# A change to a kernel

A Trainium2 kernel in raw Bass. Each change is traced through the code before it is run; then its result is given, and at the end why.

## The inputs

From the reference program:

~~~python
D_MODEL = 1024
BATCH = 1
SEQ = 512
DEPTH = 1
CHUNK = 64
D_SHORT = D_MODEL
D_CONF = D_MODEL
SHORT_K = 3
CONF_K = 31
D_FF = -(-8 * D_MODEL // (3 * 256)) * 256
N_MOD = 6
EPS = 1e-6
LN_EPS = 1e-5
SPLITS = (D_SHORT, 2 * D_SHORT, 3 * D_SHORT,
          3 * D_SHORT + D_CONF, 3 * D_SHORT + 2 * D_CONF,
          3 * D_SHORT + 2 * D_CONF + D_MODEL)
D_IN = 3 * D_SHORT + 2 * D_CONF + 2 * D_MODEL
DEPTH_2 = 2
N_A_LAYERS = DEPTH_2 // 2
N_B_LAYERS = DEPTH_2 - N_A_LAYERS
GDN_HEADS = 8
GDN_DK = 128
GDN_DV = 128
GDN_QK_WIDTH = GDN_HEADS * GDN_DK
GDN_V_WIDTH = GDN_HEADS * GDN_DV
GDN_CONV = 4
GDN_CHUNK = 64
GDN_IN_WIDTH = 2 * GDN_QK_WIDTH + 2 * GDN_V_WIDTH + 2 * GDN_HEADS
FOX_HEADS = 16
FOX_HD = 64
FOX_WIDTH = FOX_HEADS * FOX_HD
FOX_QBLOCK = 128
KV_WIDTH = 2 * FOX_WIDTH + FOX_HEADS
D_FF_2 = int(math.ceil(8 * D_MODEL / 3 / 256) * 256)
RMS_EPS = 1e-6
_drawn_inputs = setup_inputs
def setup_inputs(seed=0):
    out = dict(first_inputs(seed))
    for name, value in second_inputs(seed + 1).items():
        if name != "x":
            out[name + "_2"] = value
    return out
def setup_inputs(seed=0):
    import zlib
    import numpy as np
    out = dict(_drawn_inputs(seed))
    spreads = {}
    factors = {'conv_conf_b': 6.405, 'conf_ln_g': 4.876, 'conf_ln_b': 8.0}
    for name, (base, spread) in spreads.items():
        noise = np.random.default_rng([zlib.crc32(name.encode()), seed]).standard_normal(out[name].shape)
        drawn = base * np.exp(spread * noise) if base else spread * noise
        out[name] = __import__('jax').numpy.asarray(drawn.astype(out[name].dtype))
    for name, factor in factors.items():
        out[name] = (out[name] * factor).astype(out[name].dtype)
    return out
~~~

## The kernel

This version passes the check below. Parts that the changes do not touch are left out, as marked.

~~~python
from contextlib import ExitStack, contextmanager
import concourse.bass as bass
import numpy as np
from concourse import mybir
F32 = mybir.dt.float32
F32R = mybir.dt.float32r
BF16 = mybir.dt.bfloat16
ACT = mybir.ActivationFunctionType
ALU = mybir.AluOpType
P = 128
D = 1024
T = 512
KT = D // P
DFF = 2816
FT = DFF // P
RING = 4
AHEAD = RING
UNIT = 8 * P
SHORT_K, CONF_K = 3, 31
ADA_COLS = 256
# ... lines 21 to 26 stand in the diff
          ("kv_norm_2", 8), ("gdn_conv_2", 24 * 4), ("gdn_out_norm_2", 1)]
PCOL, _n = {}, 0
for _name, _w in PARAMS:
    PCOL[_name] = _n
    _n += _w
NPARAM = _n
PHASES = [("conf_in", 16), ("short_in", 24), ("mix_a", 16), ("gate_b", 8), ("conf_out", 8), ("w_o", 8),
          ("ffn_in", 2 * FT), ("ffn_out", FT),
          ("gdn_qkv", 24), ("gdn_z", 8), ("gdn_out", 8), ("ffn_in_a", 2 * FT), ("ffn_out_a", FT),
          ("fox_k", 8), ("fox_v", 8), ("fox_q", 8), ("fox_o", 8), ("ffn_in_b", 2 * FT), ("ffn_out_b", FT)]
FIRST, _n = {}, 0
for _name, _w in PHASES:
    FIRST[_name] = _n
# ... lines 40 to 45 left out
XR, _n = {}, 0
for _name, _w in INPUTS:
    XR[_name] = _n
# ... lines 49 to 57 left out
class Steps:
    def __init__(self, eng, sem):
        self.eng, self.sem, self.n, self.i, self.per = eng, sem, 0, None, 0
# ... lines 61 to 70 left out
    def step(self, ins):
        ins.then_inc(self.sem, 1)
        self.n += 1
        return self.value()
    def after(self, mark):
        if mark is not None:
            self.eng.wait_ge(self.sem, mark)
    def wait(self):
        self.eng.wait_ge(self.sem, self.value())
    def seq(self, ins):
        self.step(ins)
        self.wait()
def program(nc, xT, params, weights, ada, small_w, rows, consts, out):
    ctx = ExitStack()
    with ctx:
        def at(name, where, shape, dt=F32):
            return nc.alloc_sbuf_tensor_at(name, shape, dt, offset=where)
        place = [-(-nc.sbuf_base // 32) * 32]
        def sb(name, shape, dt=F32):
            t = at(name, place[0], shape, dt)
            place[0] += -(-int(np.prod(shape[1:])) * 4 // 32) * 32
            return t
# ... lines 93 to 95 left out
        X = sb("X", [P, KT, T])
# ... lines 97 to 99 left out
        par = sb("par", [P, NPARAM])
        mod = sb("mod", [P, 48])
        gain = sb("gain", [P, 2, KT])
        silu_c = sb("silu_c", [P, KT])
        ones = sb("ones", [P, P])
        eps6 = sb("eps6", [P, 1])
        eps5 = sb("eps5", [P, 1])
        spare = sb("spare", [P, 24])
        joint_gain = sb("joint_gain", [P, KT])
        total = sb("total", [P, T])
        square = sb("square", [P, T])
        rstd = sb("rstd", [P, T])
# ... lines 112 to 118 stand in the diff
        small_lo = sb("small_lo", [P, 2, KT, 16], F32R)
        row = sb("row", [P, 32])
        tok = sb("tok", [P, 16, NCH * HEADS])
        BIG = place[0]
        assert BIG + BIG_BYTES <= nc.sbuf_usable_end, (BIG, nc.sbuf_usable_end)
        f_hi = at("f_hi", BIG, [P, FT, T], F32R)
        f_lo = at("f_lo", BIG + FT * T * 4, [P, FT, T], F32R)
        U = at("U", BIG, [P, KT, CONF_K - 1 + T])
        UC = at("UC", BIG + 17344, [P, KT, T])
        y_hi = at("y_hi", BIG + 33728, [P, KT, T], F32R)
        y_lo = at("y_lo", BIG + 50112, [P, KT, T], F32R)
        ada_w = at("ada_w", BIG + 66496, [P, ADA_BUFS, KT, ADA_COLS])
        gate = at("gate", BIG + 66496, [P, KT, T])
# ... lines 132 to 162 left out
        def pcol(name, j):
            return par[:, PCOL[name] + j:PCOL[name] + j + 1]
        bank = [ctx.enter_context(nc.psum_tensor(f"bank{b}", [P, T], F32)) for b in range(8)]
        stat = bank[7]
        ada_ps = bank[6]
        def sem(name):
            return ctx.enter_context(nc.semaphore(name))
        raw_landed = [sem(f"raw_landed{s}") for s in range(RING)]
        w_rounded = sem("w_rounded")
        w_split = sem("w_split")
        w_used = sem("w_used")
        bank_free = sem("bank_free")
# ... lines 175 to 180 stand in the diff
        rstd_ready = sem("rstd_ready")
        silu_c_ready = sem("silu_c_ready")
        ada_landed = [sem(f"ada_landed{s}") for s in range(ADA_BUFS)]
        ada_sum_ready = sem("ada_sum_ready")
        ada_ps_ready = sem("ada_ps_ready")
        gain_ready = sem("gain_ready")
        ln_scaled = sem("ln_scaled")
        ln_silu = sem("ln_silu")
# ... lines 189 to 240 left out
        out_stored = sem("out_stored")
        block = ctx.enter_context(nc.Block())
        @block.sync
        def _(sp):
            def load(s, u, wait):
                if wait is not None:
# ... lines 247 to 256 stand in the diff
            for u in range(UNITS // RING * RING, UNITS):
                load(u % RING, u, u - RING + 1)
            for n in range(4):
                sp.wait_ge(out_ready, 2 * n + 2)
                sp.dma_start(out.rearrange("(k p) t -> p k t", p=P)[:, 2 * n:2 * n + 2, :], X[:, 2 * n:2 * n + 2, :]
                             ).then_inc(out_stored, 16)
            sp.wait_ge(out_stored, 64)
        @block.gpsimd
        def _(pool):
            def low(s, u1):
                pool.wait_ge(w_rounded, u1)
                nc.gpsimd.tensor_tensor(w_lo[:, s, :], raw[:, s, :], w_hi[:, s, :].bitcast(F32),
                                        ALU.subtract).then_inc(w_split, 1)
# ... lines 270 to 275 left out
        def _(act):
            st = Steps(act, act_steps)
            def round_unit(u, i=None, per=0):
                if u + (0 if i is None else per) >= UNITS + per * (i is not None):
                    return
                s = u % RING
                if i is None:
                    landed, free = 16 * (u // RING + 1), u - RING + 1
                else:
                    landed, free = i * (16 * per // RING) + 16 * (u // RING + 1), i * per + (u - RING + 1)
                act.wait_ge(raw_landed[s], landed)
                if u >= RING or i is not None:
                    act.wait_ge(w_used, free)
                nc.scalar.activation(w_hi[:, s, :], raw[:, s, :], ACT.Copy).then_inc(w_rounded, 1)
            def rstd_of(n, scale, eps):
                act.wait_ge(stat_ready, n)
                st.seq(nc.scalar.activation(rstd[:], stat[:], ACT.Ln, bias=eps[:], scale=scale))
                nc.scalar.activation(rstd[:], rstd[:], ACT.Exp, scale=-0.5).then_inc(rstd_ready, 1)
# ... lines 294 to 303 left out
            def round_units(phase):
                u0 = FIRST[phase]
                n = min(COUNT[phase], UNITS - AHEAD - u0)
                with act.Fori(0, n // RING) as i:
                    for j in range(RING):
                        round_unit(u0 + j + AHEAD, i, RING)
                for u in range(u0 + n // RING * RING, u0 + n):
                    round_unit(u + AHEAD)
# ... lines 312 to 336 left out
            def gate_pairs_scaled(phase):
                u0 = FIRST[phase]
                pair0 = 0 if phase == "ffn_in_a" else FT
                with act.Fori(0, COUNT[phase] // 4) as i:
                    for j in range(4):
                        if j % 2 == 0:
                            act.wait_ge(a_scaled, i * 2 + (pair0 + j // 2 + 1))
# ... lines 344 to 363 stand in the diff
            u0 = FIRST["short_in"]
            with act.Fori(0, 2) as i:
                for j in range(12):
                    if j % 3 == 0:
                        act.wait_ge(w_used, i * 12 + (u0 + j + 1))
                        act.wait_ge(bank_free, i * 12 + (u0 + j + 2))
                        nc.scalar.activation(act_out[:, (j // 3) % 2, :], bank[(u0 + j) % RING][:], ACT.Copy
                                             ).then_inc(gated, 1)
                    round_unit(u0 + j + AHEAD, i, 12)
            u0 = FIRST["mix_a"]
            for j in range(16):
                load_ada(ADA_FIRST + j)
                if j % 2 == 1:
                    act.wait_ge(w_used, u0 + j + 1)
                    act.wait_ge(bank_free, u0 + j // 2 * 2 + 2)
# ... lines 379 to 392 stand in the diff
            gate_pairs("ffn_in", ACT.Silu, 0)
            def last_tiles(m0):
                for m in range(m0, m0 + 4):
                    act.wait_ge(x_new, m + 1)
                    nc.scalar.activation(x_hi[:, m, :], X[:, m, :], ACT.Copy, scale=joint_gain[:, m:m + 1]
                                         ).then_inc(hi_ready, 1)
# ... lines 399 to 404 left out
            act.wait_ge(stat_ready, 5)
            st.seq(nc.scalar.activation(act_out[:, 0, :], stat[:], ACT.Ln, bias=eps6[:], scale=1.0 / D))
            nc.scalar.activation(act_out[:, 0, :], act_out[:, 0, :], ACT.Exp, scale=-0.5).then_inc(rstd_ready, 1)
            act.dma_start(small_raw[:], small_w).then_inc(inputs_landed, 16)
            act.dma_start(row[:], rows.partition_broadcast(P).rearrange("p a b -> p (a b)")).then_inc(inputs_landed, 16)
            act.wait_ge(rstd_joined, 1)
            st.seq(nc.scalar.activation(tmp[:], tmp[:], ACT.Ln, bias=eps6[:], scale=1.0 / D))
            nc.scalar.activation(tmp[:], tmp[:], ACT.Exp, scale=-0.5).then_inc(rstd_ready, 1)
            u0 = FIRST["gdn_qkv"]
            with act.Fori(0, 6) as i:
                for j in range(4):
# ... lines 416 to 418 left out
                    nc.scalar.activation(t, t, ACT.Silu).then_inc(silu_out, 1)
# ... lines 420 to 510 left out
            for s in range(STEPS + 2):
                h, b = s // QB, s % QB
                if s < STEPS:
# ... lines 514 to 517 left out
                    nc.scalar.activation(prob[s % 2][:, 0:(b + 1) * P], score[s % 2][:, 0:(b + 1) * P], ACT.Exp,
                                         scale=-1.0, bias=q[:, 0:1], accum_out=q[:, 1:2]).then_inc(exp_done, 1)
# ... lines 520 to 529 left out
        def _(pe):
# ... lines 531 to 535 left out
            def unit(u, hi, lo, ready, i=None, per=0):
# ... lines 537 to 540 left out
                for k in range(KT):
                    if ready is not None:
                        pe.wait_ge(x_ready, ready + k + 1)
                    last = product(bank[s][:], s, k, hi, lo, k, k == 0, k == KT - 1)
                last.then_inc(w_used, 1)
            def units(phase, hi, lo, ready, sums=()):
                u0, done = FIRST[phase], 0
                if ready is not None:
                    done = RING
                    for k in range(KT):
                        pe.wait_ge(x_ready, ready + k + 1)
                        for j in range(RING):
# ... lines 553 to 556 left out
                            last = product(bank[u % RING][:], u % RING, k, hi, lo, k, k == 0, k == KT - 1)
# ... lines 558 to 565 left out
            def small(which):
                for c in range(NCH):
                    for k in range(KT):
                        for t, (x, w) in enumerate(((x_hi, small_hi), (x_hi, small_lo), (x_lo, small_hi))):
                            last = nc.tensor.matmul(bank[6][:, c * 16:(c + 1) * 16], x[:, k, bass.ts(c, P)],
                                                    w[:, which, k, :], start=k == 0 and t == 0,
                                                    stop=k == KT - 1 and t == 2)
                for c in range(NCH):
                    last = nc.tensor.matmul(bank[6][:, 128 + c:129 + c], rstd[0:1, bass.ts(c, P)], ones[0:1, 0:1],
                                            start=True, stop=True)
                return last
            def ffn_out(phase, ready):
                u0 = FIRST[phase]
                for half in range(2):
                    for k2 in range(FT // 2):
# ... lines 581 to 583 left out
                        if k2 == 0:
                            pe.wait_ge(bank_free, u0 + RING)
                        if half == 0:
                            pe.wait_ge(x_ready, ready + 2 * k2 + 2)
                        for m in range(4):
                            for kk in range(2):
                                k = 2 * k2 + kk
                                last = product(bank[4 * half + m][:], s, kk * 4 + m, f_hi, f_lo, k,
                                               k == 0, k == FT - 1)
                        last.then_inc(w_used, 1)
            def sum_over_partitions(n):
                pe.wait_ge(sum_ready, n)
# ... lines 596 to 607 stand in the diff
                last.then_inc(stat_part if m < KT - 1 else stat_ready, 1)
            for k in range(ADA_FIRST):
                ada_columns(k)
            units("conf_in", x_hi, x_lo, 0)
            units("short_in", x_hi, x_lo, None)
            u0 = FIRST["mix_a"]
            for j in range(16):
                if j % 2 == 0:
# ... lines 616 to 627 stand in the diff
            units("w_o", x_hi, x_lo, 24)
            sum_over_partitions(3)
            units("ffn_in", x_hi, x_lo, 32)
            ffn_out("ffn_out", XR["ffn_h"])
            units("gdn_qkv", x_hi, x_lo, XR["gdn_x"], (4, 5))
            u0 = FIRST["gdn_z"]
            pe.wait_ge(tok_dve, 1)
# ... lines 635 to 673 left out
            for p in range(HEADS // 2 + 1):
                if p < HEADS // 2:
                    for h in (2 * p, 2 * p + 1):
# ... lines 677 to 686 left out
                        for c in range(NCH):
                            g = decay[:, c * HEADS + h:c * HEADS + h + 1].broadcast_to([P, P])
                            last = nc.tensor.matmul(bank[0][:, bass.ts(c, P)], g, upper, start=True, stop=True)
                        last.then_inc(head_products, 1)
                        for c in range(NCH):
                            g = beta[:, c * HEADS + h:c * HEADS + h + 1].broadcast_to([P, P])
                            last = nc.tensor.matmul(bank[1][:, bass.ts(c, P)], g, ident, start=True, stop=True)
                        last.then_inc(head_products, 1)
                        for c in range(NCH):
                            kc = qkv[:, 8 + h, bass.ts(c, P)]
                            last = nc.tensor.matmul(bank[2][:, bass.ts(c, P)], kc, kc, start=True, stop=True)
                        last.then_inc(head_products, 1)
                        for c in range(NCH):
                            last = nc.tensor.matmul(bank[3][:, bass.ts(c, P)], qkv[:, 8 + h, bass.ts(c, P)],
                                                    qkv[:, h, bass.ts(c, P)], start=True, stop=True)
                        last.then_inc(head_products, 1)
                for lv in range(LEVELS):
                    if p < HEADS // 2:
                        for n in range(2):
# ... lines 706 to 710 left out
                            for c in range(NCH):
                                r = ident if lv == 0 else inv[n][:, c, :]
                                last = nc.tensor.matmul(bank[4 + 2 * n][:, bass.ts(c, P)],
# ... lines 714 to 717 left out
                    if p < HEADS // 2 and lv in (0, 1):
                        h = 2 * p + lv
                        for w in range(2):
                            if h >= 1:
                                pe.wait_ge(turned_used, 2 * h - 1 + w)
                            for c in range(NCH):
                                last = nc.tensor.transpose(bank[2 + w][:, bass.ts(c, P)],
# ... lines 725 to 753 left out
            for hv in range(2):
                for k2 in range(KT // 2):
# ... lines 756 to 760 left out
                    for t in range(QB):
# ... lines 762 to 764 left out
                        for kk in range(2):
                            k = 2 * k2 + kk
                            for i, (x, w) in enumerate(((x_hi, w_hi), (x_hi, w_lo), (x_lo, w_hi))):
                                last = nc.tensor.matmul(b[:], x[:, k, bass.ts(t, P)], w[:, s, bass.ts(kk, T)],
# ... lines 769 to 774 left out
            for c in range(NCH):
                last = nc.tensor.matmul(bank[7][0:16, bass.ts(c, P)], tok[:, 8:10, :].rearrange(
# ... lines 777 to 786 left out
            for s in range(STEPS + 3):
                if s < STEPS:
# ... lines 789 to 792 left out
                    acc = bank[s % 3]
# ... lines 794 to 799 left out
                if 2 <= s < STEPS + 2:
# ... lines 801 to 804 left out
                    for kb in range(s2 % QB + 1):
                        last = nc.tensor.transpose(bank[3 + s2 % 2][:, bass.ts(kb, P)],
                                                   prob[s2 % 2][:, bass.ts(kb, P)], ident)
                    last.then_inc(prob_turned, 1)
                if s >= 3:
# ... lines 810 to 815 left out
                    for kb in range(b + 1):
                        last = nc.tensor.matmul(bank[5 + h // 2 % 2][rows_, bass.ts(b, P)],
# ... lines 818 to 826 left out
        def _(dve):
# ... lines 828 to 832 left out
            def add_square(src, first):
                if first:
                    st.seq(V.tensor_tensor(total[:], src, src, ALU.mult))
                else:
                    st.seq(V.tensor_tensor(square[:], src, src, ALU.mult))
                    st.seq(V.tensor_tensor(total[:], total[:], square[:], ALU.add))
            def tile(t, m):
                return t[:, bass.ds(m, 1), :].rearrange("p a t -> p (a t)") if not isinstance(m, int) else t[:, m, :]
            def conv_taps(src, dst, odd, name, m, taps, bias=None, counted=True):
# ... lines 842 to 844 left out
                marks = [None, None]
                for k in range(taps):
                    acc = (dst, odd)[k % 2]
                    st.after(marks[k % 2])
                    if k == 0 and bias is not None:
                        ins = V.tensor_scalar(acc, src[:, 0:T], weight(0), par[:, bass.ds(m + PCOL[bias], 1)],
                                              ALU.mult, ALU.add)
                    elif k < 2:
                        ins = V.tensor_scalar(acc, src[:, k:k + T], weight(k), None, ALU.mult)
                    else:
                        ins = V.scalar_tensor_tensor(acc, src[:, k:k + T], weight(k), acc, ALU.mult, ALU.add)
# ... lines 856 to 859 left out
                ins = V.tensor_tensor(dst, dst, odd, ALU.add)
# ... lines 861 to 864 left out
            def give_back(n):
                V.memset(spare[:, len(given):len(given) + 1], 0.0).then_inc(bank_free, n)
                given.append(n)
            V.memset(eps6[:], 1e-6)
            V.memset(eps5[:], 1e-5).then_inc(bank_free, RING)
            V.memset(U[:, :, 0:CONF_K - 1], 0.0)
            V.memset(prod_pad[:, 0:3], 0.0)
            V.memset(ones[:], 1.0).then_inc(consts_ready, 1)
# ... lines 873 to 895 stand in the diff
            g = par[:, PCOL["norm_mix_g"]:PCOL["norm_mix_g"] + 8]
            st.seq(V.scalar_tensor_tensor(gain[:, 0, :], mod[:, 8:16], 1.0, g, ALU.add, ALU.mult))
            def modulated_input(n, which, shift):
                dve.wait_ge(rstd_ready, n)
                buf, marks, highs = (tmp, square), {}, {}
                for t in range(KT + 2):
# ... lines 902 to 921 left out
            with st.loop(4, CONF_K + 1) as i:
                for j in range(2):
                    dve.wait_ge(gated, i * 2 + (j + 1))
                    V.tensor_tensor(tile(U, i * 2 + j)[:, CONF_K - 1:], bank[(u0 + 2 * j) % RING][:],
                                    act_out[:, j, :], ALU.mult).then_inc(bank_free, 2)
# ... lines 927 to 930 left out
            with st.loop(2, 4 * (SHORT_K + 2) + 2 * (CONF_K + 1)) as i:
                for r in range(4):
# ... lines 933 to 940 left out
                    dve.wait_ge(gated, i * 4 + (8 + r + 1))
                    dve.wait_ge(w_used, i * 12 + (cu + 2))
                    V.tensor_tensor(prod_pad[:, 3:], bank[(cu + 1) % RING][:], act_out[:, r % 2, :],
                                    ALU.mult).then_inc(bank_free, 2)
                    filled(1)
                    dve.wait_ge(bank_free, i * 12 + (cu + 2 + RING))
                    for _ in conv_taps(prod_pad[:, 4 - SHORT_K:], tmp[:], rstd[:], "conv_short_w", m, SHORT_K):
                        filled(2)
                    dve.wait_ge(w_used, i * 12 + (cu + 3))
                    V.tensor_tensor(tmp[:], tmp[:], bank[(cu + 2) % RING][:], ALU.mult).then_inc(bank_free, 1)
                    filled(2)
                    dve.wait_ge(bank_free, i * 12 + (cu + 3 + RING))
                    high = st.step(V.tensor_copy(tile(y_hi, m), tmp[:]))
                    filled(1)
                    st.after(high)
                    V.tensor_tensor(tile(y_lo, m), tmp[:], tile(y_hi, m).bitcast(F32), ALU.subtract
                                    ).then_inc(x_ready, 1)
                    filled(4)
                    dve.wait_ge(x_ready, i * 4 + (8 + r + 1))
# ... lines 960 to 1004 stand in the diff
                dve.wait_ge(bank_free, u0 + j + 1 + RING)
                st.seq(V.tensor_tensor(tmp[:], tmp[:], mixed[:, j, :], ALU.add))
                split(tmp[:], x_hi[:, j, :], x_lo[:, j, :])
                dve.wait_ge(x_ready, 24 + j + 1)
            def add_to_residual(banks, when, scale, freed):
                for j in range(KT):
                    dve.wait_ge(w_used, when(j))
                    ins = V.scalar_tensor_tensor(X[:, j, :], banks[j][:], mod[:, scale + j:scale + j + 1],
                                                 X[:, j, :], ALU.mult, ALU.add)
                    if freed(j):
                        ins.then_inc(bank_free, freed(j)[0])
                        dve.wait_ge(bank_free, freed(j)[1])
# ... lines 1017 to 1020 left out
                    else:
                        st.seq(V.tensor_tensor(square[:], X[:, j, :], X[:, j, :], ALU.mult))
                        ins = V.tensor_tensor(total[:], total[:], square[:], ALU.add)
                        st.seq(ins) if j < KT - 1 else ins.then_inc(sum_ready, 1)
# ... lines 1025 to 1028 left out
            def ffn_in(phase, gated0, ready):
                u1 = FIRST[phase]
                with st.loop(FT // 2, 2) as i:
                    for j in range(2):
                        dve.wait_ge(gated, i * 2 + (gated0 + j + 1))
                        dve.wait_ge(w_used, i * 4 + (u1 + 2 * j + 2))
                        V.tensor_tensor(tmp[:], bank[(u1 + 2 * j + 1) % RING][:], act_out[:, j, :], ALU.mult
                                        ).then_inc(bank_free, 2)
                        dve.wait_ge(bank_free, i * 4 + (u1 + 2 * j + 2 + RING))
                        m = i * 2 + j
                        st.seq(V.tensor_copy(tile(f_hi, m), tmp[:]))
                        V.tensor_tensor(tile(f_lo, m), tmp[:], tile(f_hi, m).bitcast(F32), ALU.subtract
                                        ).then_inc(x_ready, 1)
                        dve.wait_ge(x_ready, i * 2 + (ready + j + 1))
            def sum_squares(src, j):
                if j == 0:
                    st.seq(V.tensor_tensor(total[:], src, src, ALU.mult))
                else:
# ... lines 1047 to 1053 stand in the diff
                V.scalar_tensor_tensor(X[:, j, :], bank[j][:], mod[:, 40 + j:41 + j], X[:, j, :],
                                       ALU.mult, ALU.add).then_inc(x_new, 1)
                if j == KT - 1:
                    dve.wait_ge(x_new, KT)
                    give_back(FT)
                dve.wait_ge(hi_ready, j + 1)
                V.scalar_tensor_tensor(x_lo[:, j, :], X[:, j, :], joint_gain[:, j:j + 1], x_hi[:, j, :].bitcast(F32),
                                       ALU.mult, ALU.subtract).then_inc(x_ready, 1)
                dve.wait_ge(tile_squared, j + 1)
                dve.wait_ge(squares_added, j)
                if j == 0:
                    V.tensor_copy(total[:], act_out[:, 0, :])
                    V.tensor_copy(square[:], act_out[:, 1, :]).then_inc(squares_added, 1)
                elif j < KT - 1:
                    V.tensor_tensor(total[:], total[:], act_out[:, 0, :], ALU.add)
                    V.tensor_tensor(square[:], square[:], act_out[:, 1, :], ALU.add).then_inc(squares_added, 1)
                else:
                    V.tensor_tensor(total[:], total[:], act_out[:, 0, :], ALU.add).then_inc(sum_ready, 1)
                    V.tensor_tensor(square[:], square[:], act_out[:, 1, :], ALU.add).then_inc(sum_ready, 1)
            def ffn_in_scaled(phase, gated0, pair0, ready):
                u1 = FIRST[phase]
                with st.loop(FT // 2, 4) as i:
                    for j in range(2):
                        dve.wait_ge(w_used, i * 4 + (u1 + 2 * j + 1))
                        V.tensor_tensor(act_out[:, j, :], bank[(u1 + 2 * j) % RING][:], rstd[:], ALU.mult
                                        ).then_inc(a_scaled, 1)
                        dve.wait_ge(a_scaled, i * 2 + (pair0 + j + 1))
                        dve.wait_ge(w_used, i * 4 + (u1 + 2 * j + 2))
                        V.tensor_tensor(tmp[:], bank[(u1 + 2 * j + 1) % RING][:], rstd[:], ALU.mult
                                        ).then_inc(bank_free, 2)
                        dve.wait_ge(gated, i * 2 + (gated0 + j + 1))
                        dve.wait_ge(bank_free, i * 4 + (u1 + 2 * j + 2 + RING))
                        st.seq(V.tensor_tensor(tmp[:], tmp[:], act_out[:, j, :], ALU.mult))
                        m = i * 2 + j
                        st.seq(V.tensor_copy(tile(f_hi, m), tmp[:]))
                        V.tensor_tensor(tile(f_lo, m), tmp[:], tile(f_hi, m).bitcast(F32), ALU.subtract
                                        ).then_inc(x_ready, 1)
                        dve.wait_ge(x_ready, i * 2 + (ready + j + 1))
            def add_tile_square(k, m):
                dve.wait_ge(tile_squared, 8 * k + m + 1)
                if m == 0:
                    ins = V.tensor_copy(total[:], act_out[:, 0, :])
                else:
                    dve.wait_ge(squares_added, 7 * k + m)
                    ins = V.tensor_tensor(total[:], total[:], act_out[:, m % 2, :], ALU.add)
                ins.then_inc(squares_added if m < KT - 1 else sum_ready, 1)
            def residual_and_input(n, k, name, j0, in_name, in_j0, ready, high0):
                dve.wait_ge(rstd_ready, n)
                buf, marks = (tmp, square), {}
                for t in range(KT + 2):
# ... lines 1104 to 1114 left out
                    if 1 <= t <= KT:
                        m = t - 1
                        st.after(marks[m])
                        V.tensor_tensor(X[:, m, :], X[:, m, :], buf[m % 2][:], ALU.add).then_inc(x_new, 1)
                    if t >= 2:
                        add_tile_square(k, t - 2)
            def take_mix(k, banks, when, freed):
                for j in range(KT):
                    dve.wait_ge(w_used, when(j))
# ... lines 1124 to 1129 left out
            def take_mix_units(k, phase):
                u0 = FIRST[phase]
                take_mix(k, [bank[(u0 + j) % RING] for j in range(8)], lambda j: u0 + j + 1, lambda j: 1)
            def take_mix_ffn(k, phase):
                u2 = FIRST[phase]
                take_mix(k, bank, lambda j: u2 + (FT // 2) * (1 + j // 4), lambda j: FT if j == KT - 1 else 0)
            dve.wait_ge(rstd_ready, 4)
            dve.wait_ge(stat_ready, 6)
            st.seq(V.tensor_tensor(tmp[:], bank[6][:], act_out[:, 0, :], ALU.mult))
            V.tensor_tensor(tmp[:], tmp[:], act_out[:, 0, :], ALU.mult).then_inc(rstd_joined, 1)
# ... lines 1140 to 1146 stand in the diff
                            ALU.subtract).then_inc(tok_dve, 1)
            u0 = FIRST["gdn_qkv"]
            with st.loop(6, 4 * 4 + 1) as i:
                st.seq(V.scalar_tensor_tensor(tile(X, i), tile(X, i), par[:, bass.ds(i + PCOL["final_norm_g"], 1)],
                                              act_out[:, 0, :], ALU.mult, ALU.mult))
                for j in range(4):
                    m = i * 4 + j
                    dve.wait_ge(w_used, i * 4 + (u0 + j + 1))
                    V.tensor_tensor(prod_pad[:, 3:], bank[(u0 + j) % RING][:], rstd[:], ALU.mult
                                    ).then_inc(bank_free, 1)
                    dve.wait_ge(bank_free, i * 4 + (u0 + j + 1 + RING))
                    *taps, last = conv_taps(prod_pad, tile(qkv, m), tmp[:], "gdn_conv_2", m, 4, counted=False)
                    last.then_inc(silu_in, 1)
# ... lines 1160 to 1163 left out
            def square_head(r, src):
                if r >= 2:
                    dve.wait_ge(sq_summed, r - 1)
                V.tensor_tensor((square, total)[r % 2][:], src, src, ALU.mult).then_inc(sq_ready, 1)
# ... lines 1168 to 1285 left out
            for h in range(HEADS):
# ... lines 1287 to 1289 left out
                V.scalar_tensor_tensor(tmp[:], qkv[:, 16 + h, :], pcol("gdn_out_norm_2", 0), act_out[:, h % 2, :],
                                       ALU.mult, ALU.mult).then_inc(head_rstd_used, 1)
                dve.wait_ge(head_rstd_used, 17 + h)
                st.seq(V.tensor_tensor(tmp[:], tmp[:], z_gate[:, h, :], ALU.mult))
                split(tmp[:], og_hi[:, h, :], og_lo[:, h, :])
                dve.wait_ge(x_ready, XR["gdn_o"] + h + 1)
# ... lines 1296 to 1302 stand in the diff
            for m in range(KT):
                dve.wait_ge(hi_ready, 24 + m + 1)
                V.scalar_tensor_tensor(q_lo[:, m, :], X[:, m, :], pcol("pre_mix_norm_2", 8 + m),
                                       q_hi[:, m, :].bitcast(F32), ALU.mult, ALU.subtract).then_inc(x_ready, 1)
            u0 = FIRST["fox_k"]
            for j in range(8):
                dve.wait_ge(w_used, u0 + j + 1)
                V.tensor_tensor(kf[:, j, :], bank[(u0 + j) % RING][:], rstd[:], ALU.mult).then_inc(bank_free, 1)
# ... lines 1311 to 1321 left out
            V.tensor_tensor(soft, soft, part, ALU.add).then_inc(tok_dve, 1)
            u0 = FIRST["fox_v"]
            for hv in range(2):
                dve.wait_ge(w_used, u0 + 4 * (hv + 1))
# ... lines 1326 to 1343 left out
            def take_heads(t):
# ... lines 1345 to 1347 left out
                V.tensor_tensor(q_lo[:, t, :], o, q_hi[:, t, :].bitcast(F32), ALU.subtract).then_inc(x_ready, 1)
# ... lines 1349 to 1367 left out
                    st.seq(V.reciprocal(q[:, 2:3], q[:, 1:2]))
                    V.tensor_scalar(prob[s1 % 2][:, 0:e], prob[s1 % 2][:, 0:e], q[:, 2:3], None, ALU.mult
                                    ).then_inc(prob_ready, 1)
                if s >= 12 and (s - 12) % 8 == 0:
                    take_heads((s - 12) // 8)
            take_heads(7)
# ... lines 1374 to 1380 stand in the diff
            for t in range(KT + 1):
                if t < KT:
                    if t >= 2:
                        dve.wait_ge(out_ready, t - 1)
                    marks[t] = st.step(V.scalar_tensor_tensor(buf[t % 2][:], mix[:, t, :],
                                                              pcol("post_ffn_norm_2", 8 + t), rstd[:],
# ... lines 1387 to 1410 left out
def kernel(**inputs):
# ... lines 1412 to 1432 left out
    params = np.concatenate([columns(a[name], name) for name, _ in PARAMS], axis=1)
    ada = np.ascontiguousarray(a["w_ada"][0].reshape(KT, P, ADA_CHUNKS, ADA_COLS).transpose(2, 1, 0, 3))
# ... lines 1435 to 1443 left out
~~~

## The check

Each version is built for the chip and then run in the instruction-level simulator with its race detector on. The run must end, and the outputs must be finite and agree with the reference within bounds. A version can fail by a data race, a semaphore race, a deadlock, NaN or inf, wrong values, a read of memory that it has not written, or a refusal by the build. The simulator fills memory that was never written with NaN and refuses most reads of bytes that still belong to an earlier tile.

## Change 1, to the kernel above

~~~diff
--- before.py
+++ after.py
@@ -21,6 +21,7 @@
 ADA_BUFS = 3
 ADA_CHUNKS = 6 * D // ADA_COLS
 ADA_FIRST = 2 * D // ADA_COLS
+ADA_PE = ADA_FIRST
 PARAMS = [("norm_mix_g", 8), ("norm_ffn_g", 8), ("final_norm_g", 8), ("conv_conf_b", 8), ("conf_ln_g", 8),
           ("conf_ln_b", 8), ("c", 8), ("b_ada", 48), ("conv_short_w", 8 * SHORT_K), ("conv_conf_w", 8 * CONF_K),
           ("pre_mix_norm_2", 16), ("post_mix_norm_2", 16), ("pre_ffn_norm_2", 16), ("post_ffn_norm_2", 16),
@@ -112,7 +113,8 @@
         act_out = sb("act_out", [P, 2, T])
         tmp = sb("tmp", [P, T])
         prod_pad = sb("prod_pad", [P, 3 + T])
-        ada_acc = sb("ada_acc", [P, ADA_COLS])
+        ada_acc = at("ada_acc", place[0], [P, 2, 2 * ADA_COLS])
+        place[0] += 4 * ADA_COLS
         tri = at("tri", place[0] - 4 * ADA_COLS, [P, 2, P])
         small_raw = at("small_raw", place[0] - 4 * ADA_COLS, [P, 2 * KT * 16])
         small_hi = sb("small_hi", [P, 2, KT, 16], F32R)
@@ -175,6 +177,7 @@
         x_ready = sem("x_ready")
         gated = sem("gated")
         inputs_landed = sem("inputs_landed")
+        params_landed = sem("params_landed")
         consts_ready = sem("consts_ready")
         sum_ready = sem("sum_ready")
         stat_ready = sem("stat_ready")
@@ -247,10 +250,19 @@
                     sp.wait_ge(w_split, wait)
                 sp.dma_start(raw[:, s, :], weights[bass.ds(u, 1), :, :].rearrange("a p n -> (a p) n")
                              ).then_inc(raw_landed[s], 16)
+            def load_ada(k):
+                if k >= ADA_BUFS:
+                    sp.wait_ge(ada_ps_ready, k - ADA_BUFS + 1)
+                sp.dma_start(ada_w[:, k % ADA_BUFS, :, :], ada[k]).then_inc(ada_landed[k % ADA_BUFS], 16)
+            sp.dma_start(par[:], params).then_inc(params_landed, 16)
             sp.dma_start(X[:], xT.rearrange("(k p) t -> p k t", p=P)).then_inc(inputs_landed, 16)
-            sp.dma_start(par[:], params).then_inc(inputs_landed, 16)
+            for k in range(ADA_BUFS):
+                load_ada(k)
             for s in range(RING):
                 load(s, s, None)
+                load_ada(ADA_BUFS + s)
+            for k in range(ADA_BUFS + RING, ADA_FIRST):
+                load_ada(k)
             with sp.Fori(0, UNITS // RING - 1) as i:
                 for s in range(RING):
                     load(s, i * RING + (RING + s), i * RING + (s + 1))
@@ -344,20 +356,21 @@
                             nc.scalar.activation(act_out[:, j // 2, :], act_out[:, j // 2, :], ACT.Silu
                                                  ).then_inc(gated, 1)
                         round_unit(u0 + j + AHEAD, i, 4)
-            act.wait_ge(inputs_landed, 32)
+            act.wait_ge(params_landed, 16)
+            nc.scalar.activation(silu_c[:], par[:, PCOL["c"]:PCOL["c"] + 8], ACT.Silu).then_inc(silu_c_ready, 1)
+            act.wait_ge(inputs_landed, 16)
             for m in range(KT):
                 if m >= 2:
                     act.wait_ge(stat_part, m - 1)
                 nc.scalar.activation(act_out[:, m % 2, :], X[:, m, :], ACT.Square).then_inc(first_squares, 1)
             for n in range(AHEAD):
                 round_unit(n)
-            nc.scalar.activation(silu_c[:], par[:, PCOL["c"]:PCOL["c"] + 8], ACT.Silu).then_inc(silu_c_ready, 1)
             def load_ada(k):
-                if k >= ADA_BUFS:
-                    act.wait_ge(ada_sum_ready, k - ADA_BUFS + 1)
+                if k - ADA_BUFS < ADA_PE:
+                    act.wait_ge(ada_ps_ready, k - ADA_BUFS + 1)
+                else:
+                    act.wait_ge(ada_sum_ready, k - ADA_BUFS + 1 - ADA_PE)
                 act.dma_start(ada_w[:, k % ADA_BUFS, :, :], ada[k]).then_inc(ada_landed[k % ADA_BUFS], 16)
-            for k in range(ADA_FIRST):
-                load_ada(k)
             act.wait_ge(consts_ready, 1)
             rstd_of(1, 1.0 / D, eps6)
             gate_pairs("conf_in", ACT.Sigmoid, 1)
@@ -379,14 +392,17 @@
                     nc.scalar.activation(act_out[:, (j // 2) % 2, :], bank[(u0 + j) % RING][:], ACT.Sigmoid
                                          ).then_inc(gated, 1)
                 round_unit(u0 + j + AHEAD)
-            round_units("gate_b")
-            act.wait_ge(bank_free, FIRST["gate_b"] + 8 + RING)
-            nc.scalar.activation(gate[:], gate[:], ACT.Sigmoid).then_inc(gated, 1)
-            rstd_of(3, 1.0 / D, eps5)
-            for m in range(KT):
-                act.wait_ge(ln_scaled, m + 1)
-                nc.scalar.activation(UC[:, m, :], UC[:, m, :], ACT.Silu, scale=pcol("conf_ln_g", m),
-                                     bias=pcol("conf_ln_b", m)).then_inc(ln_silu, 1)
+                if j == 13:
+                    rstd_of(3, 1.0 / D, eps5)
+            u0 = FIRST["gate_b"]
+            for j in range(8):
+                act.wait_ge(w_used, u0 + j + 1)
+                act.wait_ge(bank_free, u0 + j + RING)
+                nc.scalar.activation(gate[:, j, :], bank[(u0 + j) % RING][:], ACT.Sigmoid).then_inc(bank_free, 1)
+                round_unit(u0 + j + AHEAD)
+                act.wait_ge(ln_scaled, j + 1)
+                nc.scalar.activation(UC[:, j, :], UC[:, j, :], ACT.Silu, scale=pcol("conf_ln_g", j),
+                                     bias=pcol("conf_ln_b", j)).then_inc(ln_silu, 1)
             round_units("conf_out")
             round_units("w_o")
             rstd_of(4, 1.0 / D, eps6)
@@ -596,12 +612,23 @@
                 b, t = (bank[6], square) if n == 5 else (stat, total)
                 nc.tensor.matmul(b[:], ones[:], t[:], start=True, stop=True).then_inc(stat_ready, 1)
             def ada_columns(k):
-                pe.wait_ge(ada_sum_ready, k + 1)
+                if k < ADA_PE:
+                    pe.wait_ge(ada_landed[k % ADA_BUFS], 16 * (k // ADA_BUFS + 1))
+                else:
+                    pe.wait_ge(ada_sum_ready, k + 1 - ADA_PE)
                 for b in range(ADA_COLS // P):
-                    last = nc.tensor.matmul(ada_ps[:, 2 * k + b:2 * k + b + 1], ada_acc[:, bass.ts(b, P)],
-                                            ones[:, 0:1], start=True, stop=True)
+                    col = ada_ps[:, 2 * k + b:2 * k + b + 1]
+                    if k < ADA_PE:
+                        for j in range(KT):
+                            last = nc.tensor.matmul(col, ada_w[:, k % ADA_BUFS, j, bass.ts(b, P)], silu_c[:, j:j + 1],
+                                                    start=j == 0, stop=j == KT - 1)
+                    else:
+                        for j in range(2):
+                            last = nc.tensor.matmul(col, ada_acc[:, k % 2, bass.ts(2 * j + b, P)], ones[:, 0:1],
+                                                    start=j == 0, stop=j == 1)
                 last.then_inc(ada_ps_ready, 1)
             pe.wait_ge(consts_ready, 1)
+            pe.wait_ge(silu_c_ready, 1)
             for m in range(KT):
                 pe.wait_ge(first_squares, m + 1)
                 last = nc.tensor.matmul(stat[:], ones[:], act_out[:, m % 2, :], start=m == 0, stop=m == KT - 1)
@@ -616,12 +643,13 @@
                     unit(u0 + j, y_hi, y_lo, 8 if j == 0 else None)
                 else:
                     unit(u0 + j, x_hi, x_lo, None)
-                if j == 5:
+                if j == 3:
                     sum_over_partitions(1)
-                if j == 9:
+                if j == 11:
                     sum_over_partitions(2)
-                if j >= 1:
-                    ada_columns(ADA_FIRST + j - 1)
+                if j >= 2:
+                    ada_columns(ADA_FIRST + j - 2)
+            ada_columns(ADA_CHUNKS - 2)
             ada_columns(ADA_CHUNKS - 1)
             units("gate_b", x_hi, x_lo, None)
             units("conf_out", y_hi, y_lo, 16)
@@ -873,23 +901,29 @@
             dve.wait_ge(consts_ready, 1)
             def ada_chunk(k):
                 b = k % ADA_BUFS
+                chain = (tmp[:, 0:ADA_COLS], tmp[:, ADA_COLS:T],
+                         prod_pad[:, 3:3 + ADA_COLS], prod_pad[:, 3 + ADA_COLS:3 + T])
                 dve.wait_ge(ada_landed[b], 16 * (k // ADA_BUFS + 1))
-                if k >= 1:
-                    dve.wait_ge(ada_ps_ready, k)
-                odd = tmp[:, 0:ADA_COLS]
-                marks = [None, None]
+                if k > ADA_PE:
+                    dve.wait_ge(ada_sum_ready, k - ADA_PE)
+                marks = [None] * 4
                 for j in range(KT):
-                    acc = (ada_acc[:], odd)[j % 2]
-                    st.after(marks[j % 2])
-                    marks[j % 2] = st.step(
-                        V.tensor_scalar(acc, ada_w[:, b, j, :], silu_c[:, j:j + 1], None, ALU.mult) if j < 2 else
-                        V.scalar_tensor_tensor(acc, ada_w[:, b, j, :], silu_c[:, j:j + 1], acc, ALU.mult, ALU.add))
-                st.after(marks[0])
-                st.after(marks[1])
-                V.tensor_tensor(ada_acc[:], ada_acc[:], odd, ALU.add).then_inc(ada_sum_ready, 1)
+                    n = j % 4
+                    st.after(marks[n])
+                    marks[n] = st.step(
+                        V.tensor_scalar(chain[n], ada_w[:, b, j, :], silu_c[:, j:j + 1], None, ALU.mult) if j < 4 else
+                        V.scalar_tensor_tensor(chain[n], ada_w[:, b, j, :], silu_c[:, j:j + 1], chain[n],
+                                               ALU.mult, ALU.add))
+                    yield
+                for mark in marks:
+                    st.after(mark)
+                if k - 2 >= ADA_PE:
+                    dve.wait_ge(ada_ps_ready, k - 1)
+                V.tensor_tensor(ada_acc[:, k % 2, :], tmp[:], prod_pad[:, 3:], ALU.add).then_inc(ada_sum_ready, 1)
+                yield
+            dve.wait_ge(inputs_landed, 16)
+            dve.wait_ge(params_landed, 16)
             dve.wait_ge(silu_c_ready, 1)
-            for k in range(ADA_FIRST):
-                ada_chunk(k)
             b_ada = par[:, PCOL["b_ada"]:PCOL["b_ada"] + 48]
             dve.wait_ge(ada_ps_ready, ADA_FIRST)
             st.seq(V.tensor_tensor(mod[:, 0:16], ada_ps[:, 0:16], b_ada[:, 0:16], ALU.add))
@@ -960,45 +994,68 @@
                     if r % 2 == 1:
                         for _ in fill:
                             pass
-            u0 = FIRST["mix_a"]
+            def layer_norm():
+                both, marks = (total, square), [None, None]
+                for m in range(2, KT + 1):
+                    n = m % 2
+                    st.after(marks[n])
+                    if m < KT:
+                        a = UC[:, m - 2, :] if m < 4 else both[n][:]
+                        marks[n] = st.step(V.tensor_tensor(both[n][:], a, UC[:, m, :], ALU.add))
+                    else:
+                        st.after(marks[1])
+                        V.tensor_tensor(total[:], total[:], square[:], ALU.add).then_inc(sum_ready, 1)
+                    yield
+                dve.wait_ge(stat_ready, 2)
+                mean = st.step(V.tensor_scalar(rstd[:], stat[:], 1.0 / D, None, ALU.mult))
+                yield
+                st.after(mean)
+                marks, squared, added = {}, {}, None
+                for t in range(KT + 2):
+                    if t < KT:
+                        marks[t] = st.step(V.tensor_tensor(UC[:, t, :], UC[:, t, :], rstd[:], ALU.subtract))
+                        yield
+                    if 1 <= t <= KT:
+                        m = t - 1
+                        st.after(marks[m])
+                        st.after(added)
+                        squared[m] = st.step(V.tensor_tensor((total if m == 0 else square)[:], UC[:, m, :],
+                                                             UC[:, m, :], ALU.mult))
+                        yield
+                        if m >= 1:
+                            st.after(squared[m])
+                            ins = V.tensor_tensor(total[:], total[:], square[:], ALU.add)
+                            if m == KT - 1:
+                                ins.then_inc(sum_ready, 1)
+                            else:
+                                added = st.step(ins)
+                            yield
+                dve.wait_ge(rstd_ready, 2)
+                for m in range(KT):
+                    V.tensor_tensor(UC[:, m, :], UC[:, m, :], rstd[:], ALU.mult).then_inc(ln_scaled, 1)
+                    yield
+            u0, norm = FIRST["mix_a"], layer_norm()
             for j in range(8):
                 dve.wait_ge(gated, 16 + j + 1)
                 V.tensor_tensor(mixed[:, j, :], bank[(u0 + 2 * j) % RING][:], act_out[:, j % 2, :], ALU.mult
                                 ).then_inc(bank_free, 2)
-                ada_chunk(ADA_FIRST + 2 * j)
-                ada_chunk(ADA_FIRST + 2 * j + 1)
-                if j == 1:
-                    st.seq(V.tensor_tensor(total[:], UC[:, 0, :], UC[:, 1, :], ALU.add))
-                    for m in range(2, KT):
-                        ins = V.tensor_tensor(total[:], total[:], UC[:, m, :], ALU.add)
-                        st.seq(ins) if m < KT - 1 else ins.then_inc(sum_ready, 1)
-                if j == 3:
-                    dve.wait_ge(stat_ready, 2)
-                    st.seq(V.tensor_scalar(rstd[:], stat[:], 1.0 / D, None, ALU.mult))
-                    for m in range(KT):
-                        st.seq(V.tensor_tensor(UC[:, m, :], UC[:, m, :], rstd[:], ALU.subtract))
-                        if m < KT - 1:
-                            add_square(UC[:, m, :], m == 0)
-                    st.seq(V.tensor_tensor(square[:], UC[:, KT - 1, :], UC[:, KT - 1, :], ALU.mult))
-                    V.tensor_tensor(total[:], total[:], square[:], ALU.add).then_inc(sum_ready, 1)
+                for n in range(2):
+                    for t, _ in enumerate(ada_chunk(ADA_FIRST + 2 * j + n)):
+                        if (j == 0 and t % 2 == 1) or (2 <= j < 5 and t % 2 == 1) or (j == 7 and t % 2 == 1):
+                            next(norm, None)
+            for _ in norm:
+                pass
             dve.wait_ge(ada_ps_ready, ADA_CHUNKS)
             st.seq(V.tensor_tensor(mod[:, 16:48], ada_ps[:, 16:48], b_ada[:, 16:48], ALU.add))
             st.seq(V.tensor_tensor(joint_gain[:], par[:, PCOL["final_norm_g"]:PCOL["final_norm_g"] + 8],
                                    par[:, PCOL["pre_mix_norm_2"]:PCOL["pre_mix_norm_2"] + 8], ALU.mult))
             g = par[:, PCOL["norm_ffn_g"]:PCOL["norm_ffn_g"] + 8]
             st.seq(V.scalar_tensor_tensor(gain[:, 1, :], mod[:, 32:40], 1.0, g, ALU.add, ALU.mult))
-            u0 = FIRST["gate_b"]
-            for j in range(8):
-                dve.wait_ge(w_used, u0 + j + 1)
-                V.tensor_copy(gate[:, j, :], bank[(u0 + j) % RING][:]).then_inc(bank_free, 1)
-            dve.wait_ge(rstd_ready, 2)
-            for m in range(KT):
-                V.tensor_tensor(UC[:, m, :], UC[:, m, :], rstd[:], ALU.mult).then_inc(ln_scaled, 1)
             for m in range(KT):
                 dve.wait_ge(ln_silu, m + 1)
                 split(UC[:, m, :], y_hi[:, m, :], y_lo[:, m, :])
+            dve.wait_ge(bank_free, FIRST["conf_out"] + RING)
             u0 = FIRST["conf_out"]
-            dve.wait_ge(gated, 25)
             for j in range(8):
                 dve.wait_ge(w_used, u0 + j + 1)
                 V.tensor_tensor(tmp[:], bank[(u0 + j) % RING][:], gate[:, j, :], ALU.mult).then_inc(bank_free, 1)
@@ -1047,7 +1104,7 @@
                     st.seq(V.tensor_tensor(square[:], src, src, ALU.mult))
                     ins = V.tensor_tensor(total[:], total[:], square[:], ALU.add)
                     st.seq(ins) if j < KT - 1 else ins.then_inc(sum_ready, 1)
-            ffn_in("ffn_in", 25, XR["ffn_h"])
+            ffn_in("ffn_in", 24, XR["ffn_h"])
             u2 = FIRST["ffn_out"]
             for j in range(KT):
                 dve.wait_ge(w_used, u2 + (FT // 2) * (1 + j // 4))
@@ -1140,7 +1197,7 @@
             dve.wait_ge(rstd_ready, 5)
             V.tensor_tensor(rstd[:], tmp[:], act_out[:, 0, :], ALU.mult).then_inc(rstd_joined, 1)
             dve.wait_ge(rstd_joined, 2)
-            dve.wait_ge(inputs_landed, 64)
+            dve.wait_ge(inputs_landed, 48)
             sh = small_hi[:].rearrange("p a k n -> p (a k n)")
             st.seq(V.tensor_copy(sh, small_raw[:]))
             V.tensor_tensor(small_lo[:].rearrange("p a k n -> p (a k n)"), small_raw[:], sh.bitcast(F32),
@@ -1296,7 +1353,7 @@
             take_mix_units(1, "gdn_out")
             residual_and_input(6, 2, "post_mix_norm_2", 0, "pre_ffn_norm_2", 0, XR["ffn_x_a"], 8)
             dve.wait_ge(rstd_ready, 7)
-            ffn_in_scaled("ffn_in_a", 25 + FT, 0, XR["ffn_h_a"])
+            ffn_in_scaled("ffn_in_a", 24 + FT, 0, XR["ffn_h_a"])
             take_mix_ffn(3, "ffn_out_a")
             residual_and_input(8, 4, "post_ffn_norm_2", 0, "kv_norm_2", 0, XR["kv_x"], 16)
             dve.wait_ge(rstd_ready, 9)
@@ -1374,7 +1431,7 @@
             take_mix_units(5, "fox_o")
             residual_and_input(10, 6, "post_mix_norm_2", 8, "pre_ffn_norm_2", 8, XR["ffn_x_b"], 32)
             dve.wait_ge(rstd_ready, 11)
-            ffn_in_scaled("ffn_in_b", 25 + 2 * FT, FT, XR["ffn_h_b"])
+            ffn_in_scaled("ffn_in_b", 24 + 2 * FT, FT, XR["ffn_h_b"])
             take_mix_ffn(7, "ffn_out_b")
             dve.wait_ge(rstd_ready, 12)
             buf, marks = (tmp, square), {}
~~~

### Trace

1. The hunks in order.
 - Constants: `ADA_PE = ADA_FIRST` = 8.
 - `ada_acc` becomes [P, 2, 512] at `place[0]`, while the cursor moves only 1024 bytes.
 - New semaphore `params_landed`; `inputs_landed` loses one DMA.
 - SP issues chunks 0..7 of `ada` between the weight loads, gated by `ada_ps_ready`.
 - ACT: silu of `c` moves to the front; `load_ada` has two wait forms; `rstd_of(3, ...)` moves into `mix_a` at j == 13; the gate sigmoid goes per tile from PSUM, raising `bank_free`.
 - PE: chunks below 8 are multiplied directly, later ones through `ada_acc`; sums 1 and 2 move to j == 3 and j == 11; the columns lag by two units.
 - DVE: `ada_chunk` becomes a generator with four chains in `tmp` and `prod_pad`; `layer_norm` is a second generator, advanced between its steps.
 - The `gated` bases go 25 to 24; the `inputs_landed` wait goes 64 to 48.

2. `ada_acc` space. It covers 2·512·4 = 4096 bytes from the old start. `small_raw` and `tri` share the first 1024, then come `small_hi` (1024), `small_lo` (1024), `row` (128), and the start of `tok`. Does anything else live there during `mix_a`? The printed writers of `small_raw`, `row`, `small_hi` and `small_lo` come after `stat_ready` 5 or `rstd_ready` 5, well after chunk 23 has been consumed through `dve.wait_ge(ada_ps_ready, ADA_CHUNKS)`. The printed writers close it; the loads of `tri` and other writers of `tok` are left out.

3. Input counts. `inputs_landed` gets X 16, `small_raw` 16, `row` 16 = 48, so the last wait is right. `par` has its own count of 16, waited on by ACT and by DVE before `b_ada`. `gated`: the one whole-tile sigmoid increment is gone, so 25 becomes 24. Closed.

4. Chunks 0..7. SP waits `ada_ps_ready >= k - 2` for k >= 3. PE waits `silu_c_ready`, the eight squares, then `ada_landed[k % 3]` at 16·(k//3+1). Can SP block w1 behind chunk 3 for ever? Chunk 3 needs `ada_columns(0)`, which needs chunk 0, `silu_c` and the squares; ACT issues the squares before any `round_unit`. No cycle. The matmul operands are F32 in SBUF, output [128, 1] in bank 6, each group closed before the next opens. The Trainium skill's PSUM page says `first_mm` clears bits and not data, so finished columns survive. Closed.

5. Four chains. For chunk k, `tmp[0:256]`, `tmp[256:512]` and two halves of `prod_pad[3:515]` take tiles j % 4. The add gives columns 0..255 = chains 0+2 and 256..511 = chains 1+3. PE reads blocks `2 * j + b`: 0, 1 and 2, 3. The sum is complete. Reuse of the chains waits `ada_sum_ready >= k - 8`; reuse of an `ada_acc` half waits `ada_ps_ready >= k - 1`, which means chunk k-2 is consumed. Closed for values.

6. ACT loads in `mix_a`. At trip j, ACT first runs `load_ada(8 + j)`. For k >= 11 this is `act.wait_ge(ada_sum_ready, k - ADA_BUFS + 1 - ADA_PE)`, i.e. `ada_sum_ready >= k - 10`. Chunk c's add brings the count to c - 7. So k = 20 (j = 12) needs 10, chunk 17 added; k = 21 (j = 13) needs 11, chunk 18 added. `rstd_of(3, ...)` follows the load of j = 13 on the same engine.

7. Yields. `ada_chunk` yields after each of 8 tile operations (t = 0..7) and after the final add (t = 8). The condition takes odd t: 1, 3, 5, 7, four advances per chunk. So j = 0 gives 8 advances; j = 2, 3, 4 give 6·4 = 24; j = 7 gives 8.

8. First part of `layer_norm`. `range(2, KT + 1)` is m = 2..8, seven yields; the seventh raises `sum_ready` to 1. Advance 8 waits `stat_ready` 2 and forms the mean. This falls in j = 0, chunk 9, t = 7. Can PE reach sum 1 at its j = 3? Before it stands `ada_columns(8)` at j = 2, needing chunk 8's add, which is done; units 2 and 3 reuse banks released in `short_in`, and their weights are four units ahead. Sum 1 then finds `sum_ready` 1. No cycle here.

9. Second part. Subtractions yield 8 times, squares 8 times, additions for m = 1..7 yield 7 times: 23. They are advances 9 to 31. Advance 31 raises `sum_ready` to 2. Advance 32 resumes, passes t = 9 with nothing to do, and meets `dve.wait_ge(rstd_ready, 2)` before its first multiply.
 Where does advance 32 fall? It is the 24th of the group j = 2..4: j = 4, n = 1, chunk 8 + 9 = 17, t = 7. The add of chunk 17 belongs to t = 8 and is not yet issued, so `ada_sum_ready` stands at 9 (chunk 16).

10. Who raises `rstd_ready` to 2? `rstd_of(1, ...)` gave 1; the printed next one is `rstd_of(3, ...)` at ACT j == 13. ACT must first pass j = 12, `load_ada(20)`, needing `ada_sum_ready >= 10`. That is chunk 17's add, which sits behind DVE's wait. Could another increment break it? `ada_sum_ready` is raised only by the add in `ada_chunk`, on DVE, in order. The later `rstd_ready` increments come behind ACT's `mix_a` loop. So DVE waits for ACT and ACT waits for DVE.

11. Can PE release either? PE can reach j = 11, run sum 2 and raise `stat_ready` to 3, but it raises neither `ada_sum_ready` nor `rstd_ready`. Timing cannot help: both waits stand in program order on in-order streams, and the values are fixed. The cycle holds on every schedule.

12. Remaining places. `gate` overlaps `ada_w` slots 0 and 1; ACT's writes wait `w_used` of `gate_b`, raised by PE after it waited for `ada_sum_ready` 16, so all chunk reads are over. ACT's `bank_free` wait at u0 + j + 4 matches its own increments for j >= 1. The ending of `conv_taps`, which orders the first `UC` reads, is left out; nothing printed shows a fault there.

13. Weighing. Values, space and counts close; the one certain fault is the interleave running one advance too far in j = 4. DVE would stop in chunk 17 on `rstd_ready` 2, ACT at `load_ada(20)` on `ada_sum_ready` 10, and PE and SP would then run out of work. The forecast is a deadlock in `mix_a`.

Verdict before the run: it deadlocks (chance of passing: 3 in 100).

### Result

The version deadlocked.

~~~text
DeadlockException: Deadlock detected!
simulate(): machine quiescent with 23 timeline(s) still parked — deadlock:
  Core 0: ACT waits for DVE, DVE waits for ACT.
  The program has branches, so an instruction said to be still to come may never run.
  Core 0: ACT is stuck at I-486 (DMACopy, kernel.py:373): ada_sum_ready (Sem120) is 9 and must be >= 10. DVE I-12239 (TensorTensor, kernel.py:922) would add 1, but comes 3 instructions after I-12233, where DVE is stuck; 6 more instructions would add to it.
  Core 0: DVE is stuck at I-12233 (TensorTensor, kernel.py:1035): rstd_ready (Sem115) is 1 and must be >= 2. ACT I-501 (Activation, kernel.py:305) would add 1, but comes 11 instructions after I-486, where ACT is stuck; 10 more instructions would add to it.
  Core 0: PL is stuck at I-228 (TensorTensor, kernel.py:280): w_rounded (Sem104) is 56 and must be >= 57
~~~

## Trying a fix

Steps 9 to 11 found this: DVE's wait for `rstd_ready` 2 (now 1) precedes chunk 17's add, and ACT's `load_ada(20)` has `ada_sum_ready` 9 of 10. Advance 32 must stop before that wait; an empty `yield` there defers it to j == 7, keeping the interleave.

~~~diff
--- before.py
+++ after.py
@@ -1031,4 +1031,5 @@
                                 added = st.step(ins)
                             yield
+                yield
                 dve.wait_ge(rstd_ready, 2)
                 for m in range(KT):
~~~

Advance 32 now issues nothing, so chunk 17's add releases `load_ada(20)`. Advance 33 waits in chunk 22, after `gated` 24, which ACT raises at j == 15, behind `rstd_of(3, ...)`. The eight advances of j == 7 then fit the eight multiplies. No count or space changes. PE reaches sum 2 because `sum_ready` 2 comes at advance 31. The risk is a race or value fault behind the deadlock, in `gate_b` or in left-out lines; the printed counts there agree. Chance of passing: 85 in 100.

The patched version passed the check.

The run confirms that the cycle is gone and that no further fault shows in the simulator; the patched version was not run on a chip. The patch cures the fault: the `yield` only moves the wait past chunk 17's add and weakens no wait. It gives up only the work of one advance at j = 4; the multiplies stay in the interleave, at j == 7. The left-out lines passed only as part of the whole.

## Why change 1 failed

The rule comes from the code: a wait deadlocks when the increment it needs stands behind another wait for something that comes after it in its own stream. Before the change, `dve.wait_ge(rstd_ready, 2)` stood after all `ada_chunk` calls, and `rstd_of(3, 1.0 / D, eps5)` after ACT's `mix_a` loop. The Trainium skill's TensorE page calls the ACT and DVE queues strict FIFO, so a chip would hang too (not run).

The trace in hindsight. The forecast was right, by the real cause. Steps 6, 7, 9 and 10 decided it, and they hold. Step 2 rested on left-out writers of `tok` and loads of `tri`, and step 12 on the left-out ending of `conv_taps`. The patched version passes, which settles, for the simulator, the doubts about `ada_acc` space, the chains and the `gate` overlap, since the patch changes none of them.

To carry over. When a generator holding cross-engine waits is advanced between the steps of another producer, count its yields against the advances and find which producer step each wait precedes; then check that the awaited engine does not need that step or a later one first.
